# A change to a kernel

A Trainium2 kernel in raw Bass. Each change is traced through the code before it is run; then its result is given, and at the end why.

## The inputs

From the reference program:

~~~python
D_MODEL = 1024
BATCH = 1
SEQ = 1024
DEPTH = 2
GRID_W = 64
N_HEADS = 16
HEAD_DIM = D_MODEL // N_HEADS
NA_ROWS = 8
NA_COLS = 16
NA_QCOLS = NA_COLS
NA_KCOLS = 2 * NA_COLS
GQA_KV_HEADS = 4
GQA_GROUP = N_HEADS // GQA_KV_HEADS
Q_BLOCK = 128
ROPE_THETA = 10000.0
ROPE_PAIRS = HEAD_DIM // 4
N_GROUPS = 4
EXPERTS_PER_GROUP = 8
N_EXPERTS = N_GROUPS * EXPERTS_PER_GROUP
TOP_K = 2
D_EXPERT = D_MODEL // 2
MOE_BLOCK = 128
N_MIXERS = 2
N_NA_LAYERS = (DEPTH + 1) // 2
N_GQA_LAYERS = DEPTH // 2
DEEPNORM_ALPHA = (2 * DEPTH) ** 0.25
DEEPNORM_BETA = (8 * DEPTH) ** -0.25
ADA_INIT = 0.2
LN_EPS = 1e-5
RMS_EPS = 1e-6
DEPTH_2 = 1
CHUNK = 64
MLA_WIDTH = D_MODEL // 2
MLA_V_DIM = 64
MLA_HEADS = MLA_WIDTH // MLA_V_DIM
MLA_QK_NOPE = 64
MLA_QK_ROPE = 32
MLA_Q_RANK = D_MODEL // 4
MLA_KV_RANK = D_MODEL // 8
GDN_WIDTH = D_MODEL // 4
GDN_HEAD_DIM = 64
GDN_HEADS = GDN_WIDTH // GDN_HEAD_DIM
GDN_CONV = 4
POOL_WIDTH = D_MODEL - MLA_WIDTH - GDN_WIDTH
POOL_GROUPS = 4
def setup_inputs(seed=0):
    out = dict(first_inputs(seed))
    for name, value in second_inputs(seed + 1).items():
        if name != "x":
            out[name + "_2"] = value
    return out
def setup_inputs(seed=0):
    import zlib
    import numpy as np
    out = dict(_drawn_inputs(seed))
    spreads = {}
    factors = {'ada_b': 3.514,
     'na_rpb': 5.571,
     'gqa_q_norm': 8.0,
     'gqa_k_norm': 8.0,
     'moe_b_group': 5.332,
     'moe_b_expert': 4.68,
     'mla_q_norm_2': 8.0,
     'mla_kv_norm_2': 7.638,
     'gdn_a_log_2': 3.067,
     'gdn_out_norm_2': 19.689,
     'pool_scale_2': 10.57,
     'router_b_group_2': 28.07,
     'router_b_expert_2': 6.434}
    for name, (base, spread) in spreads.items():
        noise = np.random.default_rng([zlib.crc32(name.encode()), seed]).standard_normal(out[name].shape)
        drawn = base * np.exp(spread * noise) if base else spread * noise
        out[name] = __import__('jax').numpy.asarray(drawn.astype(out[name].dtype))
    for name, factor in factors.items():
        out[name] = (out[name] * factor).astype(out[name].dtype)
    return out
~~~

## The kernel

This version passes the check below. Parts that the changes do not touch are left out, as marked.

~~~python
import math
from contextlib import ExitStack
import numpy as np
import concourse.bass as bass
from concourse import mybir
P = 128
F32 = mybir.dt.float32
I32 = mybir.dt.int32
U32 = mybir.dt.uint32
ALU = mybir.AluOpType
ACT = mybir.ActivationFunctionType
AX = mybir.AxisListType
ds = bass.ds
S = 1024
D = 1024
TILES = S // P
GRID_W = 64
HEAD = 64
# ... lines 19 to 25 stand in the diff
NEG = -1e30
FULL_BIAS = 15 * GRID_W
# ... lines 28 to 36 left out
    def sb(self, name, shape, dt=F32):
        return self.stack.enter_context(self.nc.sbuf_tensor(f"{self.name}_{name}", shape, dt))
    def ps(self, name, shape, dt=F32):
        return self.stack.enter_context(self.nc.psum_tensor(f"{self.name}_{name}", shape, dt))
    def sem(self, name):
        self.sems.append(self.nc.alloc_semaphore(f"{self.name}_{name}"))
        return self.sems[-1]
    def credit(self, pool, sems, source):
        spare = self.sb("spare", [1, 16])
        for sem in sems:
# ... lines 47 to 58 left out
def keep_clock(pe, bank, ident, count):
    wide = ident[:, :].unsqueeze(1).to_broadcast([P, 4, P])
    for _ in range(count):
        pe.matmul(bank[:, :].rearrange("p (m n) -> p m n", n=P), ident[:, :], wide, start=True, stop=True)
# ... lines 63 to 75 left out
def pair_attention(nc, name, qT, kT, v, oT, ident, ahead, *, heads, kv_heads):
    PAIRS, SHARE = heads // 2, heads // kv_heads
# ... lines 78 to 88 left out
        turn = [st.ps(f"turn{b}", [P, 512]) for b in range(TURN)]
# ... lines 90 to 205 left out
def front(nc, name, a, w, mods, table, spread_table, keep, qT, kT, v):
    KC, CW, QW, RING, BANKS, LEAD = D // P, 512, 2048, 4, 4, 2
    QUARTERS = len(mods) * (6 * D // QW)
    STEPS, ITEMS = KC * (QUARTERS - 1), 48
    H, R, C = a["na_rpb"].shape[1:]
    wv = w.rearrange("(c p) n -> p c n", p=P)
    xT = a["x_turned"].rearrange("(c p) s -> p c s", p=P)
# ... lines 213 to 230 left out
        w_in = [st.sem(f"w_in{j}") for j in range(2)]
# ... lines 232 to 442 left out
def neighbour_pairs(nc, name, a, spread_table, qT, kT, v, flat, ident, raw, w_out, ahead):
    H, PAIRS = 16, 8
# ... lines 445 to 455 left out
        turn = [st.ps(f"turn{e}", [P, 512]) for e in range(2)]
# ... lines 457 to 589 left out
    def step(ins):
        count[0] += 1
        ins.then_inc(sem, 1)
        eng.wait_ge(sem, base + count[0])
    return step
def last_norm(nc, name, x, given, alpha, x_out, pairs, gates, ident):
    HALF, DEEP = D // 2, 4
# ... lines 597 to 599 left out
        xt, first, second = (st.sb(n, [P, TILES, D]) for n in ("xt", "first", "second"))
# ... lines 601 to 705 left out
        ident = a["kept_ident"]
        wt = st.sb("wt", [P, KC, W])
        g, b, bs, gs = given
# ... lines 709 to 717 left out
        turn = [st.ps(f"turn{j}", [P, 512]) for j in range(TURN)]
        warmed, t_in, tables, shaping = (st.sem(n) for n in ("warmed", "t_in", "tables", "shaping"))
        w_in = [st.sem(f"w_in{c}") for c in range(GROUPS)]
# ... lines 721 to 727 left out
        parts = ((0, HQ), (HQ, NH))
# ... lines 729 to 937 left out
        ident = a["kept_ident"]
        wt = st.sb("wt", [P, KC, W])
        uq, ukv = st.sb("uq", [P, 2, MH * DK]), st.sb("ukv", [P, MH, 2, HEAD])
        g, b, bs, gs = given
# ... lines 942 to 953 left out
        turn = [st.ps(f"turn{j}", [P, 512]) for j in range(TURN)]
        up = [st.ps(f"up{j}", [P, 512]) for j in range(2)]
        warmed, t_in, u_in, shaping = (st.sem(n) for n in ("warmed", "t_in", "u_in", "shaping"))
        w_in = [st.sem(f"w_in{c}") for c in range(GROUPS)]
# ... lines 958 to 1230 left out
def latent_attention(nc, name, qT, kT, v_dram, ident, ahead, *, heads, dk, taps, shifted):
    PAIRS = heads // 2
# ... lines 1233 to 1248 left out
        turn = [st.ps(f"turn{b}", [P, 512]) for b in range(TURN)]
# ... lines 1250 to 1398 left out
    sources = row(mod, part), ln_g.partition_broadcast(P), ln_b.partition_broadcast(P), row(mod_next, part_next), row(mod_next, part_next + 1)
    return list(zip(given, sources)) + [(wr, w_router.rearrange("(c p) n -> p c n", p=P))]
def out_norm(nc, name, weight_of, wr, given, x, alpha, x_out, h_out, keep, srcT, place=lambda k: k, room=None, x_room=None):
    KC, HALF, TURN = D // P, D // 2, 3
    R = wr.shape[2]
    gate, g, b, shift, scale = given
    with Stage(nc, name) as st:
        ident, lg = keep["ident"], keep["raw"]
# ... lines 1407 to 1411 left out
        turn = [st.ps(f"turn{j}", [P, 512]) for j in range(TURN)]
# ... lines 1413 to 1418 left out
        order, fills = [], {}
# ... lines 1420 to 1423 left out
        with st.block() as block:
# ... lines 1425 to 1497 left out
            def _(dve):
# ... lines 1499 to 1503 left out
                for t in range(TILES):
# ... lines 1505 to 1525 left out
                    dve.sem_inc(x_ready, 1)
# ... lines 1527 to 1537 stand in the diff
                      + [P * (pairs + LONE + i) for i in range(R - top0)])
        self.cap = [HALF_P] * SMALL + [96] * (LONE + SPLIT) + [P] * (R - top0)
        self.cap[-1] += P * tops
        self.stair = [96.0 if split0 <= r < top0 else 0.0 for r in range(R)]
        pair = [(i, [(2 * i, 0, HALF_P), (2 * i + 1, HALF_P, HALF_P)]) for i in range(pairs)]
# ... lines 1543 to 1549 stand in the diff
        first, last = {}, {}
        for n, (_, parts) in enumerate(self.blocks):
            for r, _, _ in parts:
                first.setdefault(r, n)
# ... lines 1554 to 1564 stand in the diff
            for r, _, _ in self.blocks[i][1]:
                if first[r] == i:
                    home = min(homes[m], key=lambda s: free[s])
                    for s, matrix in enumerate(matrices[m], home):
                        uses[s] += 1
                        self.units.append((matrix, r, s, before[s]))
                        self.place[matrix, r] = s, uses[s]
                        free[s], before[s] = turns.index((m, last[r])), (m, last[r])
SMALL, GROUP = 16, 3
def mixture(nc, name, keep, bt, constants, h, wg, wu, wd, pairs, layer, row_table, gate_row, ahead, layout):
    F = wg.shape[-1]
    KC, FC = D // P, F // P
    UNIT = KC * F
    RING, SPILL_BLOCKS, TURNS = layout.slots, layout.spill, layout.spill // GROUP
    G, E, T, X = N_GROUPS, PER_GROUP, TILES, N_EXPERTS
    by_expert = lambda w: w.rearrange("l e (p c) f -> (l e) p (c f)", p=P)
    sources = {"g": by_expert(wg), "u": by_expert(wu), "d": by_expert(wd)}
# ... lines 1582 to 1588 stand in the diff
    DEEP = 4 if layout.joint else 3
    ident, cst, raw, tok_id = (keep[n] for n in ("ident", "cst", "raw", "tok_id"))
    with Stage(nc, name) as st:
        sb = st.sb
        x, xT = sb("x", [P, DEEP, D]), sb("xT", [P, 2, KC, P])
        below = xT[:, 1].rearrange("p k s -> p (k s)")[:, 0:SPILL_BLOCKS * X].rearrange("p (b n) -> p b n", n=X)
        w = sb("w", [P, RING, UNIT])
        sg, hid, hidT, yt = sb("sg", [P, 2, F]), sb("hid", [P, 2, F]), sb("hidT", [P, FC, P]), sb("yt", [P, 2, D])
        at_pos = yt[:, :, :].rearrange("p e (n q) -> p (e n) q", q=P)
        gate = keep["flat"][:, 0:D]
        list_room = Room(keep["flat"][:, D:])
# ... lines 1600 to 1606 stand in the diff
        hot = [in_hid(f"hot{k}", [P, T, E]) for k in range(2)]
        diff, ediff, den, gt = sb("diff", [P, T]), sb("ediff", [P, T]), sb("den", [P, T]), keep["gates"]
        oh, numbered = listed("oh", [P, 2, T, X]), listed("numbered", [P, 2, T, X])
        both, upto, sums = listed("both", [P, T, X]), listed("upto", [P, T, X]), in_hid("sums", [P, X])
        key, order, cnt, own_key = in_sg("key", [P, X]), sb("order", [X, 1]), in_sg("cnt", [P, X]), sb("own_key", [X, 1])
        lower, by_rank, ranked, number_of = in_sg("lower", [X, X]), in_sg("by_rank", [X, X]), in_sg("ranked", [X, X]), sb("number_of", [X, 1])
        picks, pos, rank = listed("picks", [P, 2, T, X]), in_hid("pos", [P, 2, T]), listed("rank", [P, T, X])
# ... lines 1614 to 1619 left out
        pf_spill, due = in_hid("pf_spill", [P, SPILL_BLOCKS]), in_hid("due", [P, TURNS])
        pl, ps, turns = sb("pl", [1, X], U32), sb("ps", [1, SPILL_BLOCKS], U32), sb("turns", [1, 1], U32)
# ... lines 1622 to 1638 stand in the diff
        done["g"] = done["u"] if layout.joint else st.sem("g_done")
        up_of = [gp[j][:, F:2 * F] if layout.joint else up[j][:, 0:F] for j in range(2)]
        ht_done, sg_done, hid_done, ht_cp = (st.sem(n) for n in ("ht_done", "sg_done", "hid_done", "ht_cp"))
        xh_done, x_cp, y_cp = ([st.sem(f"{n}{e}") for e in range(2)] for n in ("xh_done", "x_cp", "y_cp"))
        so_x, so_t, so_w, so_gu, so_sg, so_hid, so_ht, so_hcp, so_dn, so_st, so_out = (
            st.sem(f"spill_{n}") for n in ("x", "t", "w", "gu", "sg", "hid", "ht", "hcp", "dn", "st", "out"))
        so_cp, so_y = ([st.sem(f"spill_{n}{e}") for e in range(2)] for n in ("cp", "y"))
        half = [slice(0, 4), slice(4, 8)]
# ... lines 1647 to 1652 stand in the diff
        wide = lambda v: v[:, :, :].rearrange("p t n -> p (t n)")
        flat = lambda v: v[:, :, :, :].rearrange("p k t n -> p (k t) n")
        both_k = lambda v: v.unsqueeze(1).to_broadcast([P, 2, T, X])
        def pieces(n):
            parts = layout.blocks[n][1]
            size = min(P if width == P else width & -width for _, _, width in parts)
            return [(r, slice(row + s, row + s + size)) for r, row, width in parts for s in range(0, width, size)]
        def spilled(eng):
            eng.wait_ge(d, at["spills"])
            return eng.value_load(turns[0:1, 0:1], min_val=0, max_val=TURNS)
        def copy_x(eng, copy, n, e):
            eng.wait_ge(xh_done[e], n + 1)
            bank = turn[(n + 1 + e) % 2] if n > 1 else turn[e]
            copy(xT[:, n % 2, half[e]], bank[:, :].rearrange("p (c s) -> p c s", c=4)).then_inc(x_cp[e], 1)
        def cols(e):
            return slice(e * 512, (e + 1) * 512)
        at = {}
        with st.block() as block:
            @block.vector
            def _(dve):
                step_ = steps(dve, d, 0)
                n = [0]
                def step(ins, tag=None):
                    step_(ins)
                    n[0] += 1
                    if tag:
                        at[tag] = n[0]
                def choose():
                    step(dve.tensor_tensor(lg[:, :, :], raw[:, :, :], over_t(bt[:, :]), ALU.add))
                    step(dve.tensor_reduce(m[:, :], lg[:, :, 0:G], AX.X, ALU.max))
                    step(dve.tensor_tensor(gs[:, :, :], lg[:, :, 0:G], col(m[:, :], G), ALU.subtract), "gs")
# ... lines 1684 to 1699 left out
                    step(dve.tensor_tensor(both[:, :, :].rearrange("p t (g e) -> p t g e", g=G), chosen, by_group(first[:, :, :]), ALU.mult), "both")
# ... lines 1701 to 1703 left out
                    for t in range(1, T - 1):
                        step(dve.tensor_tensor(upto[:, t:t + 1], upto[:, t - 1:t], both[:, t:t + 1], ALU.add), "upto")
# ... lines 1706 to 1731 stand in the diff
                    step(dve.tensor_scalar(second[:, 0:LISTED], ri_ps[:, 0:LISTED], float(S), float(S), ALU.is_ge, ALU.mult))
                    step(dve.tensor_tensor(ri[:, 0:LISTED], ri_ps[:, 0:LISTED], second[:, 0:LISTED], ALU.subtract), "rows")
# ... lines 1734 to 1765 left out
                    step(dve.tensor_copy(ps[:, :], pf_spill[0:1, :]), "owners")
# ... lines 1767 to 1781 left out
                def product(n):
                    dve.wait_ge(sg_done, n + 1)
# ... lines 1784 to 1793 stand in the diff
                with dve.Fori(0, TURNS) as turn_no:
                    with dve.If(turn_no < spills):
                        for j in range(GROUP):
                            i = turn_no * GROUP + j
# ... lines 1798 to 1813 stand in the diff
                        copy_x(dve, dve.tensor_copy, n_ + 1, 0)
                    for e in range(2):
                        weigh_y(n_ - 1, e)
                for e in range(2):
                    weigh_y(N - 1, e)
            @block.sync
# ... lines 1820 to 1825 stand in the diff
                def load(m_, r, slot, before):
                    expert = sp.value_load(pl[0:1, r:r + 1], min_val=0, max_val=LAYERS_EXPERTS - 1)
# ... lines 1828 to 1834 stand in the diff
                    with sp.If(turn_no < spills):
                        for j in range(GROUP):
                            i = turn_no * GROUP + j
                            sp.wait_ge(d, at["owners"])
                            expert = sp.value_load(ps[0:1, ds(i, 1)], min_val=0, max_val=LAYERS_EXPERTS - 1)
                            sp.wait_ge(so_dn, i + 1)
                            for s, m_ in zip(spare, "gud"):
                                sp.dma_start(w[:, s], sources[m_][ds(expert, 1)].rearrange("a p n -> (a p) n")).then_inc(so_w, 16)
# ... lines 1843 to 1845 left out
                sp.wait_ge(d, at["gates"])
# ... lines 1847 to 1850 left out
                for j in range(2):
# ... lines 1852 to 1876 stand in the diff
                for k in range(2):
                    for t in range(T):
                        pool.indirect_dma_start(out=row_table, out_offset=bass.IndirectOffsetOnAxis(ap=pu[:, k, t:t + 1], axis=0),
                                                in_=tok_id[:, k, t:t + 1], in_offset=None).then_inc(t_st, 16)
                pool.wait_ge(t_st, 16 * 2 * T)
                with nc.allow_non_contiguous_dma(reason="one token number per row"):
                    pool.dma_start(goal[:, LISTED:], row_table[LISTED * P:ROWS * P, :].rearrange("(b p) o -> p (b o)", p=P)).then_inc(spill_in, 16)
                pool.wait_ge(spill_in, 16)
                pool.tensor_copy(number_f, goal[:, LISTED:]).then_inc(sorted_out, 1)
                pool.wait_ge(sorted_out, 1)
                pool.tensor_scalar(second[:, LISTED:], number_f, float(S), -float(S), ALU.is_ge, ALU.mult).then_inc(sorted_out, 1)
                pool.wait_ge(sorted_out, 2)
                pool.tensor_tensor(number_f, number_f, second[:, LISTED:], ALU.add).then_inc(sorted_out, 1)
                pool.wait_ge(sorted_out, 3)
                pool.tensor_copy(ri[:, LISTED:], number_f).then_inc(sorted_out, 1)
                pool.wait_ge(sorted_out, 4)
                spills = spilled(pool)
                with pool.Fori(0, TURNS) as turn_no:
                    with pool.If(turn_no < spills):
                        for j in range(GROUP):
                            i = turn_no * GROUP + j
                            pool.wait_ge(so_dn, i + 1)
                            pool.tensor_copy(rcol[:, :], ri[:, ds(i + N, 1)]).then_inc(picked, 1)
                            pool.tensor_copy(gcol[:, :], goal[:, ds(i + N, 1)]).then_inc(picked, 1)
                            held(pool, st.marks, picked, i * 2 + 2)
                            pool.indirect_dma_start(out=yt[:, 1], out_offset=None, in_=h,
                                                    in_offset=bass.IndirectOffsetOnAxis(ap=rcol[:, :], axis=0),
# ... lines 1904 to 1919 left out
            def _(pe):
                def count():
                    pe.wait_ge(a_in, 48)
                    pe.wait_ge(d, at["sums"])
                    pe.matmul(cnt_ps[:, 0:X], ones[:, :], sums[:, :], start=True, stop=True)
                    pe.matmul(cnt_ps[0:X, X:X + 1], sums[:, :], ones[:, 0:1], start=True, stop=True).then_inc(counted, 1)
                    pe.matmul(rank_ps[:, 0:T * X], tri[:, :], wide(both), start=True, stop=False)
                    pe.wait_ge(d, at["upto"])
                    pe.matmul(rank_ps[:, X:T * X], ones[:, :], wide(upto)[:, 0:(T - 1) * X], start=False, stop=True).then_inc(rank_done, 1)
                def plan():
# ... lines 1930 to 1935 stand in the diff
                        last = pe.matmul(table_ps[0:X, 0:P], flat(numbered)[:, i], at_pos[:, i], start=i == 0, stop=i == 2 * T - 1)
                    last.then_inc(table_done, 1)
                    pe.wait_ge(d, at["table"])
                    pairs, lone = SMALL // 2, layout.lone
# ... lines 1940 to 1943 left out
                    if lone:
                        pe.matmul(ri_ps[0:HALF_P, pairs:pairs + lone], table[:, 0:HALF_P], by_rank[:, SMALL:split0], start=True, stop=True)
                        pe.matmul(ri_ps[HALF_P:96, pairs:pairs + lone], table[:, HALF_P:96], by_rank[:, SMALL:split0], start=True, stop=True)
# ... lines 1947 to 1952 stand in the diff
                    last.then_inc(tab_done, 1)
                def turn_x(n):
                    pe.wait_ge(x_in[n % DEEP], 16 * (n // DEEP + 1))
                    for e in range(2):
                        if n == 1:
                            pe.wait_ge(x_cp[e], 1)
                        elif n and e == 0:
                            pe.wait_ge(x_cp[1], n)
                        elif n:
                            pe.wait_ge(ht_cp, n - 1)
                        bank = turn[(n + 1 + e) % 2] if n > 1 else turn[e]
                        for c in range(4):
                            last = pe.transpose(bank[:, c * P:(c + 1) * P], x[:, n % DEEP, 4 * e + c:D:KC], ident[:, :])
                        last.then_inc(xh_done[e], 1)
                def arrived(m_, n):
                    for r, _, _ in layout.blocks[n][1]:
                        slot, use = place_of[m_, r]
                        pe.wait_ge(w_in[slot], 16 * use)
                def gate_up(n):
                    j = n % 2
                    for e in range(2):
                        pe.wait_ge(x_cp[e], n + 1)
                    if n >= 2:
                        pe.wait_ge(hid_done, n - 1)
                    if layout.joint:
                        arrived("g", n)
                        arrived("u", n)
                        for k in range(KC):
                            for r, part in pieces(n):
                                home = place_of["g", r][0]
                                last = pe.matmul(gp[j][part, :].rearrange("p (m f) -> p m f", m=2), xT[:, j, k, part], w[:, home:home + 2, k * F:(k + 1) * F],
                                                 start=k == 0, stop=k == KC - 1)
                        last.then_inc(done["u"], 1)
                    else:
                        for m_, acc in (("g", gp[j]), ("u", up[j])):
                            arrived(m_, n)
                            for k in range(KC):
                                for r, part in pieces(n):
                                    last = pe.matmul(acc[part, 0:F], xT[:, j, k, part], w[:, place_of[m_, r][0], k * F:(k + 1) * F],
                                                     start=k == 0, stop=k == KC - 1)
                            last.then_inc(done[m_], 1)
                def turn_hid(n):
                    pe.wait_ge(hid_done, n + 1)
# ... lines 1996 to 2002 left out
                def down(n):
# ... lines 2004 to 2008 left out
                    for k in range(FC):
                        for e in range(2):
                            for r, part in pieces(n):
                                last = pe.matmul(yp[e][part, :], hidT[:, k, part],
                                                 w[:, place_of["d", r][0], k * D + e * 512:k * D + (e + 1) * 512], start=k == 0, stop=k == FC - 1)
                    last.then_inc(done["d"], 1)
# ... lines 2015 to 2023 stand in the diff
                        for j in range(GROUP):
# ... lines 2025 to 2033 left out
                            for k in range(KC):
                                pe.matmul(gp[0][:, 0:F], xT[:, 0, k], w[:, spare[0], k * F:(k + 1) * F], start=k == 0, stop=k == KC - 1)
                                last = pe.matmul(up[0][:, 0:F], xT[:, 0, k], w[:, spare[1], k * F:(k + 1) * F], start=k == 0, stop=k == KC - 1)
# ... lines 2037 to 2043 stand in the diff
                                pe.wait_ge(so_y[e], i + 1)
                            for k in range(FC):
                                for e in range(2):
# ... lines 2047 to 2055 stand in the diff
                    turn_hid(n - 1)
                    if n + 1 < N:
# ... lines 2058 to 2062 left out
            def _(act):
                act_copy = lambda o, i_: act.activation(o, i_, ACT.Copy)
                def silu(n):
                    act.wait_ge(done["g"], n + 1)
                    act.activation(sg[:, n % 2], gp[n % 2][:, 0:F], ACT.Silu).then_inc(sg_done, 1)
                def copy_hid(n):
                    act.wait_ge(ht_done, n + 1)
                    act_copy(hidT[:, :, :], turn[n % 2][:, 0:FC * P].rearrange("p (c s) -> p c s", c=FC)).then_inc(ht_cp, 1)
                act.dma_start(gate, gate_row.partition_broadcast(P)).then_inc(gate_in, 16)
                act.wait_ge(d, at["gs"])
                act.activation(ge[:, :, :], gs[:, :, :], ACT.Exp).then_inc(e_done, 1)
                act.wait_ge(d, at["diff"])
                act.activation(ediff[:, :], diff[:, :], ACT.Exp).then_inc(e_done, 1)
                act.wait_ge(rank_done, 1)
                act_copy(wide(rank), rank_ps[:, 0:T * X]).then_inc(rank_cp, 1)
                act.wait_ge(planned, 1)
                act_copy(ranked[:, :], tab_ps[0:X, 3 * X:4 * X]).then_inc(ranked_cp, 1)
# ... lines 2080 to 2085 stand in the diff
                        for j in range(GROUP):
                            i = turn_no * GROUP + j
# ... lines 2088 to 2099 stand in the diff
                    copy_hid(n - 1)
                    if n + 1 < N:
# ... lines 2102 to 2105 left out
POOL_WINDOWS = (2, 4, 8, 16)
GDN_H = 4
GDN_W = GDN_H * HEAD
GDN_TAPS = 4
GDN_HELD = {"early": [11776], "z": [TILES, GDN_W], "square": [6, P], "small": [8, 64], "ab": [TILES, 2 * GDN_H], "al": [GDN_H], "dtb": [GDN_H], "og": [64]}
def gdn_loads(held, padded, first, first_ab, first_z, conv_w, a_log, dt_bias, out_gain, a):
    W, H = GDN_W, GDN_H
    early = held["early"]
# ... lines 2114 to 2116 left out
    for s in range(GDN_TAPS):
        loads.append((early[:, 6144 + s * 3 * W:6144 + (s + 1) * 3 * W], conv_w[s].partition_broadcast(P)))
        for t in range(2):
            at = (t * GDN_TAPS + s) * 3 * W
            loads.append((early[:, at:at + 3 * W], padded[t * P + s:(t + 1) * P + s, first:first + 3 * W]))
    return loads
def gdn_views(held, flat):
    W = GDN_W
    early = held["early"]
# ... lines 2126 to 2130 left out
def gdn(nc, name, padded, first, a, mixT, room, flat_room, held, past_keys, keys, dec, pooled, w_pool, ahead):
    H, W = GDN_H, GDN_W
    G, STEPS = len(POOL_WINDOWS), TILES // 2
    HALF = TILES // 2
    LEVELS = 6
    N = 2 * TILES
    C = 64
    with Stage(nc, name) as st:
        sb = st.sb
        early, z, square, small, ab, al, dtb, og = (held[n] for n in ("early", "z", "square", "small", "ab", "al", "dtb", "og"))
# ... lines 2141 to 2148 left out
        X, XT, tt = (mid[:, n * 2048:(n + 1) * 2048].rearrange("p (n w) -> p n w", w=C) for n in range(3))
# ... lines 2150 to 2158 left out
        dec, at = dec.rearrange("p (n w) -> p n w", w=C), past_keys[:, 6:8, :].rearrange("p h (n w) -> p (h n) w", w=C)
# ... lines 2160 to 2167 left out
        ident = a["kept_ident"]
        ident2, upper, masks = small[:, 0], small[:, 1], small[:, 2:]
# ... lines 2170 to 2176 stand in the diff
        ps = st.ps("ps", [P, 8, 512])
        su_v, su_a, su_p, dec_ready, gl_ready, z_ready = (st.sem(n) for n in ("su_v", "su_a", "su_p", "dec_ready", "gl_ready", "z_ready"))
# ... lines 2179 to 2181 left out
        pair = lambda n: [st.sem(f"{n}{f}") for f in range(2)]
# ... lines 2183 to 2407 left out
                def silu(t):
                    act.activation(qkv[:, t], homes[t], ACT.Silu).then_inc(silu_done, 1)
                    act.wait_ge(silu_done, t + 1)
                    if t >= 2:
                        act.wait_ge(summed, t - 1)
                    act.activation(sq[:, t % 2], qkv[:, t, 0:2 * W], ACT.Square).then_inc(squared, 1)
# ... lines 2414 to 2536 left out
                def product(f, base, left, right):
                    for i in range(16):
                        for c in range(2):
                            n = 16 * f + i
                            last = pe.matmul(ps[half(c), base + i // 8, i % 8 * C:(i % 8 + 1) * C], left[half(c), n],
                                             right[half(c)] if right is ident2 else right[half(c), n], start=True, stop=True)
                    return last
# ... lines 2544 to 2701 left out
    order = column_order()
# ... lines 2703 to 2727 left out
    step = 8 * (d - 1) + c - p % 8
    inner, edge = row & (step >= -8) & (step < 8), row & (step == step)
    return np.stack([np.where(m, 0.0, -NEG).reshape(P, -1) for m in (inner, edge)], axis=1).astype(np.float32)
def host_constants():
    f32 = np.float32
    part = np.arange(P)
    moe = [np.arange(N_GROUPS, 0, -1), np.arange(PER_GROUP, 0, -1), P * np.arange(TILES), np.arange(N_EXPERTS)]
    moe = [np.tile(np.concatenate(moe), (P, 1)), part[:, None], part[:, None] + P * np.arange(TILES)[None, :] - UNUSED_ROW]
    for tops in range(2):
# ... lines 2737 to 2742 stand in the diff
        "na_masks": window_masks(),
        "ones": np.ones((P, P), f32),
        "tri": (part[:, None] < part[None, :]).astype(f32),
        "moe_const": moe.astype(f32),
        "across": np.tile(part, (P, 1)).astype(f32),
# ... lines 2748 to 2755 left out
        keep = {"ident": tile("ident", [P, P]), "cst": tile("cst", [P, a["moe_const"].shape[1]]),
                "tok_id": tile("tok_id", [P, 2, TILES], U32), "gates": tile("gates", [P, 2, TILES]), "flat": tile("flat", [P, 43 * P])[:, :], "raw": tile("raw", [P, TILES, N_GROUPS + N_EXPERTS]),
                "bias": [tile(f"bias{i}", [P, N_GROUPS + N_EXPERTS]) for i in range(3)]}
        stages(nc, a, out, keep)
def stages(nc, a, out, keep):
# ... lines 2761 to 2771 left out
    for number, bias in enumerate((a["b_router"][0], a["b_router"][1], a["b_router_2"][0])):
# ... lines 2773 to 2786 left out
    def moe(name, number, h, w_gate, w_up, w_down, layer, gate_row, rows_behind, tops=0):
# ... lines 2788 to 2818 left out
    with nc.sbuf_tensor("mixT", [P, D // P, S], F32) as mixT:
        with nc.sbuf_tensor("k2", [P, MH, S], F32) as k2:
# ... lines 2821 to 2823 left out
            with ExitStack() as around:
                past_values = Room(keep["flat"][:, 4096:])
                held = {n: past_values.take([P] + GDN_HELD[n]) for n in ("square", "small", "ab", "og")}
                held.update({n: around.enter_context(nc.sbuf_tensor(f"gdn_{n}", [P] + shape, F32)) for n, shape in GDN_HELD.items() if n not in held})
# ... lines 2828 to 2830 left out
                keys, dec = (around.enter_context(nc.sbuf_tensor(f"gdn_{n}", [P, size], F32)) for n, size in (("keys", 6144), ("dec", 2048)))
# ... lines 2832 to 2865 left out
~~~

## The check

Each version is built for the chip and then run in the instruction-level simulator with its race detector on. The run must end, and the outputs must be finite and agree with the reference within bounds. A version can fail by a data race, a semaphore race, a deadlock, NaN or inf, wrong values, a read of memory that it has not written, or a refusal by the build. The simulator fills memory that was never written with NaN and refuses most reads of bytes that still belong to an earlier tile. The race detector takes semaphore waits and drains, with what follows from them, as order. Queue order serves between TensorE's matmuls and transposes, except in the row-tile case below; on another engine it does not order a compute instruction's write after an earlier compute instruction's read, whatever the distance. It also counts as data races, when nothing orders them, two engines on one PSUM bank and 32-partition quadrant, reads included; two matmuls from different row tiles of one tiling mode into one bank and quadrant; and two Pool instructions in which different Q7 cores both read or both write the same 16 partitions, the cores being counted from each operand's start partition. A wait on an engine's compute instruction covers its earlier compute instructions. Most reads of SBUF or PSUM bytes last written under another tensor's name are refused, padding included.

## Change 1, to the kernel above

~~~diff
--- before.py
+++ after.py
@@ -19,7 +19,7 @@
 N_GROUPS = 4
 PER_GROUP = 8
 N_EXPERTS = N_GROUPS * PER_GROUP
-ROW_BLOCKS = 43
+ROW_BLOCKS = 46
 UNUSED_ROW = 4096
 LN_EPS = 1e-5
 RMS_EPS = 1e-6
@@ -1527,11 +1527,12 @@
                     shaped(dve.tensor_tensor(h[:, j], xn[:, j], scale, ALU.mult))
                     last_step(dve.tensor_tensor(h[:, j], h[:, j], shift, ALU.add))
 HALF_P = P // 2
+PINS = 21, 22
 class Layout:
     def __init__(self, tops, slots, joint=False):
         pairs, self.tops, self.slots, self.joint = SMALL // 2, tops, slots, joint
         R = N_EXPERTS
-        self.spill = 21
+        self.spill = 24
         self.lone, self.split = LONE, SPLIT = 9, 3
         split0, top0 = SMALL + LONE, SMALL + LONE + SPLIT
         self.start = ([HALF_P * r for r in range(SMALL)] + [P * (pairs + i) for i in range(LONE)] + [P * (pairs + SPLIT * i) + 96 for i in range(SPLIT)]
@@ -1543,7 +1544,8 @@
         lone = [(pairs + i, [(SMALL + i, 0, 96), (split0 + i // SPLIT, 96, 32)]) for i in range(LONE)]
         large = [(pairs + LONE + i, [(top0 + i, 0, P)]) for i in range(R - top0)]
         second = [(large[-1][0] + 1 + i, [(R - 1, 0, P)]) for i in range(tops)]
-        self.blocks = (large[0:1] + pair[0:1] + lone[0:3] + pair[1:3] + large[3:4] + second + pair[3:4] + lone[3:6] + pair[4:5] + large[1:2] + pair[5:6]
+        self.pinned = [r for _, parts in large[0:2] for r, _, _ in parts]
+        self.blocks = (large[0:2] + pair[0:1] + lone[0:3] + pair[1:3] + large[3:4] + second + pair[3:4] + lone[3:6] + pair[4:6]
                        + lone[6:9] + pair[6:7] + large[2:3] + pair[7:8])
         self.N = len(self.blocks)
         self.listed = self.N - tops
@@ -1554,11 +1556,15 @@
                 last[r] = n
         if joint:
             matrices, homes = {"u": "gu", "d": "d"}, {"u": range(0, 2 * slots // 3, 2), "d": range(2 * slots // 3, slots)}
-            order = lambda n: (("u", n), ("d", n - 1))
+            up, down = ["u"], ["d"]
         else:
             matrices, homes = {m: m for m in "gud"}, {m: range(slots) for m in "gud"}
-            order = lambda n: (("g", n), ("u", n), ("d", n - 1))
-        turns = [(m, i) for n in range(self.N + 1) for m, i in order(n) if 0 <= i < self.N]
+            up, down = ["g", "u"], ["d"]
+        pinned = range(len(self.pinned))
+        turns = [(m, i) for i in pinned for m in up] + [(m, i) for i in pinned for m in down]
+        for n in range(len(self.pinned), self.N + 1):
+            turns += [(m, n) for m in up if n < self.N] + [(m, n - 1) for m in down if n - 1 not in pinned]
+        self.early = 3 * len(self.pinned)
         free, uses, before = [-1] * slots, [0] * slots, [None] * slots
         self.units, self.place = [], {}
         for m, i in turns:
@@ -1582,7 +1588,10 @@
     LAYERS_EXPERTS = wg.shape[0] * X
     place_of, N, LISTED = layout.place, layout.N, layout.listed
     ROWS = N + SPILL_BLOCKS
-    AHEAD = 2 * RING // 3
+    EARLY, AHEAD = layout.early, 2 * RING // 3
+    PINNED = len(layout.pinned)
+    group_of, place_in = PINS[0] // PER_GROUP, PINS[0] % PER_GROUP
+    assert [p // PER_GROUP for p in PINS] == [group_of] * PINNED and [p - PINS[0] for p in PINS] == list(range(PINNED))
     taken = {slot for _, _, slot, _ in layout.units[:AHEAD]}
     spare = [s for s in range(RING) if s not in taken][:3]
     BASE = N * P
@@ -1600,7 +1609,7 @@
         sg_room, hid_room = (Room(v[:, :, :].rearrange("p j f -> p (j f)")) for v in (sg, hid))
         listed, in_sg, in_hid = (lambda _, shape, r=r: r.take(shape) for r in (list_room, sg_room, hid_room))
         lg = listed("lg", [P, T, G + X])
-        m, gs, ge, gsum, gprob = sb("m", [P, T]), sb("gs", [P, T, G]), sb("ge", [P, T, G]), sb("gsum", [P, T]), sb("gprob", [P, T])
+        m, gs, ge, gsum, gprob = sb("m", [P, T]), listed("gs", [P, T, G]), listed("ge", [P, T, G]), sb("gsum", [P, T]), sb("gprob", [P, T])
         gfirst, og = in_hid("gfirst", [P, T, G]), in_hid("og", [P, T, G])
         sel, le, le2 = listed("sel", [P, T, G, E]), listed("le", [P, T, E]), listed("le2", [P, T, E])
         first, best = listed("first", [P, T, E]), [in_hid(f"best{k}", [P, T]) for k in range(2)]
@@ -1622,17 +1631,22 @@
         tri, ones, across = listed("tri", [P, P]), listed("ones", [P, P]), in_sg("across", [P, P])
         empty = sb("empty", [P, ROW_BLOCKS], U32)
         ri, goal, rcol, gcol = sb("ri", [P, ROWS], U32), sb("goal", [P, ROWS], U32), sb("rcol", [P, 1], U32), sb("gcol", [P, 1], U32)
+        pin_of = [in_hid(f"pin_of{k}", [P, T, PINNED]) for k in range(2)]
+        pin_row, pin_second = in_hid("pin_row", [P, PINNED]), in_hid("pin_second", [P, PINNED])
+        pin_ri, pin_goal = sb("pin_ri", [P, PINNED], U32), sb("pin_goal", [P, PINNED], U32)
         second, number_f = listed("second", [P, ROWS]), listed("number_f", [P, ROWS - LISTED])
         turn = [st.ps(f"turn{b}", [P, 512]) for b in range(2)]
         gp, up = ([st.ps(f"{n}{j}", [P, 512]) for j in range(2)] for n in ("gp", "up"))
         yp = [st.ps(f"yp{e}", [P, 512]) for e in range(2)]
         rank_ps, cnt_ps, plan_ps, table_ps, ri_ps, tab_ps = gp[0], gp[1], up[0], up[1], yp[0], yp[1]
+        pin_ps = ri_ps, table_ps
         d, e_done, a_in, filled, e_set, t_st, spill_in, gate_in, ahead_in, sorted_out = (
             st.sem(n) for n in ("d", "e_done", "a_in", "filled", "e_set", "t_st", "spill_in", "gate_in", "ahead_in", "sorted_out"))
         counted, rank_done, planned, table_done, ri_done, tab_done = (
             st.sem(n) for n in ("counted", "rank_done", "planned", "table_done", "ri_done", "tab_done"))
         rank_cp, ranked_cp, tab_cp = (st.sem(n) for n in ("rank_cp", "ranked_cp", "tab_cp"))
         zeroed, picked = st.sem("zeroed"), st.sem("picked")
+        pin_done = [st.sem(f"pin_done{i}") for i in range(PINNED)]
         x_in, stored = [st.sem(f"x_in{j}") for j in range(DEEP)], [st.sem(f"stored{j}") for j in range(2)]
         w_in = [st.sem(f"w_in{j}") for j in range(RING)]
         done = {m_: st.sem(f"{m_}_done") for m_ in ("u", "d")}
@@ -1647,6 +1661,7 @@
         rank_g, rank_e = cst[:, 0:G], cst[:, G:G + E]
         thr, number, own = cst[:, 12:12 + T], cst[:, 20:20 + X], cst[:, 52:53]
         shift = cst[:, 67:67 + 2 * T].rearrange("p (k t) -> p k t", k=2)
+        own_keyed, keyed, ranks = cst[:, 83:84], cst[:, 84:84 + X], cst[:, 84 + X:84 + 2 * X]
         starts_of, caps_of, stairs_of = (cst[0:X, 61 + 3 * layout.tops + n:62 + 3 * layout.tops + n] for n in range(3))
         over_t = lambda v: v.unsqueeze(1).to_broadcast([P, T, v.shape[1]])
         col = lambda v, n: v.unsqueeze(2).to_broadcast([P, T, n])
@@ -1706,26 +1721,46 @@
                     step(dve.tensor_tensor(diff[:, :], best[1][:, :], best[0][:, :], ALU.subtract), "diff")
                 def rank_experts():
                     dve.wait_ge(counted, 1)
-                    step(dve.scalar_tensor_tensor(key[:, :], cnt_ps[:, 0:X], float(X), number, ALU.mult, ALU.add))
-                    step(dve.scalar_tensor_tensor(own_key[:, :], cnt_ps[0:X, X:X + 1], float(X), own[0:X, :], ALU.mult, ALU.add))
+                    step(dve.scalar_tensor_tensor(key[:, :], cnt_ps[:, 0:X], float(X), keyed, ALU.mult, ALU.add))
+                    step(dve.scalar_tensor_tensor(own_key[:, :], cnt_ps[0:X, X:X + 1], float(X), own_keyed[0:X, :], ALU.mult, ALU.add))
                     step(dve.tensor_scalar(lower[:, :], key[0:X, :], own_key[:, :], None, ALU.is_lt))
                     step(dve.tensor_reduce(order[:, :], lower[:, :], AX.X, ALU.add))
-                    step(dve.tensor_scalar(by_rank[:, :], number[0:X, :], order[:, :], None, ALU.is_equal), "by_rank")
+                    step(dve.tensor_scalar(by_rank[:, :], ranks[0:X, :], order[:, :], None, ALU.is_equal), "by_rank")
                     step(dve.tensor_copy(cnt[:, :], cnt_ps[:, 0:X]))
+                def number_pins():
+                    for k in range(2):
+                        step(dve.tensor_tensor(pin_of[k][:, :, :], hot[k][:, :, place_in:place_in + PINNED],
+                                               shift[:, k].unsqueeze(2).to_broadcast([P, T, PINNED]), ALU.mult))
+                    step(dve.tensor_tensor(pin_of[0][:, :, :], pin_of[0][:, :, :], pin_of[1][:, :, :], ALU.add))
+                    step(dve.tensor_tensor(pin_of[0][:, :, :], pin_of[0][:, :, :], og[:, :, group_of:group_of + 1].to_broadcast([P, T, PINNED]), ALU.mult))
+                def place_pin(i):
+                    if i == 0:
+                        dve.wait_ge(rank_cp, 1)
+                        dve.wait_ge(a_in, 48)
+                    step(dve.tensor_tensor(xT[:, i], across[:, :].unsqueeze(1).to_broadcast([P, T, P]),
+                                           rank[:, :, PINS[i]].unsqueeze(2).to_broadcast([P, T, P]), ALU.is_equal), f"pin{i}")
+                def list_pin(i):
+                    column = slice(i, i + 1)
+                    dve.wait_ge(pin_done[i], 1)
+                    step(dve.tensor_scalar(pin_row[:, column], pin_ps[i][:, 256:257], float(UNUSED_ROW), None, ALU.add))
+                    step(dve.tensor_scalar(pin_second[:, column], pin_row[:, column], float(S), float(S), ALU.is_ge, ALU.mult))
+                    step(dve.tensor_tensor(pin_ri[:, column], pin_row[:, column], pin_second[:, column], ALU.subtract), f"pin_rows{i}")
+                    step(dve.tensor_copy(pin_goal[:, column], pin_row[:, column]), f"pin_goals{i}")
                 def list_rows():
                     for k in range(2):
                         step(dve.tensor_tensor(oh[:, k].rearrange("p t (g e) -> p t g e", g=G), og[:, :, :].unsqueeze(3).to_broadcast([P, T, G, E]),
                                                hot[k][:, :, :].unsqueeze(2).to_broadcast([P, T, G, E]), ALU.mult))
                     dve.wait_ge(planned, 1)
                     step(dve.tensor_copy(pl[:, :], plan_ps[0:1, 0:X]), "plan")
-                    dve.wait_ge(rank_cp, 1)
+                    for i in range(1, PINNED):
+                        list_pin(i)
                     step(dve.tensor_tensor(picks[:, :, :, :], oh[:, :, :, :], both_k(rank[:, :, :]), ALU.mult))
                     step(dve.tensor_reduce(pos[:, :, :].rearrange("p k t -> p (k t)"), flat(picks), AX.X, ALU.add))
-                    dve.wait_ge(a_in, 48)
                     step(dve.tensor_tensor(at_pos, across[:, :].unsqueeze(1).to_broadcast([P, 2 * T, P]),
                                            pos[:, :, :].rearrange("p k t -> p (k t)").unsqueeze(2).to_broadcast([P, 2 * T, P]), ALU.is_equal))
                     step(dve.tensor_tensor(numbered[:, :, :, :], oh[:, :, :, :],
                                            shift.unsqueeze(3).to_broadcast([P, 2, T, X]), ALU.mult), "numbered")
+                def turn_lists():
                     dve.wait_ge(table_done, 1)
                     step(dve.tensor_scalar(table[:, :], table_ps[0:X, 0:P], float(UNUSED_ROW), None, ALU.add), "table")
                     dve.wait_ge(ri_done, 1)
@@ -1784,10 +1819,17 @@
                     dve.wait_ge(done["u"], n + 1)
                     dve.tensor_tensor(hid[:, n % 2], sg[:, n % 2], up_of[n % 2], ALU.mult).then_inc(hid_done, 1)
                 choose()
+                number_pins()
                 rank_experts()
+                for i in range(PINNED):
+                    place_pin(i)
+                list_pin(0)
                 list_rows()
                 count_spills()
+                turn_lists()
+                copy_x(dve, dve.tensor_copy, 0, 0)
                 place_rows()
+                product(0)
                 for e in range(2):
                     dve.sem_inc(so_y[e], 1)
                 spills = spilled(dve)
@@ -1798,16 +1840,14 @@
                             dve.wait_ge(so_t, i + 1)
                             dve.tensor_copy(xT[:, 0, half[0]], turn[0][:, :].rearrange("p (c s) -> p c s", c=4)).then_inc(so_cp[0], 1)
                             dve.wait_ge(so_sg, i + 1)
-                            dve.tensor_tensor(hid[:, 0], sg[:, 0], up[0][:, 0:F], ALU.mult).then_inc(so_hid, 1)
+                            dve.tensor_tensor(hid[:, 1], sg[:, 1], up[0][:, 0:F], ALU.mult).then_inc(so_hid, 1)
                             dve.wait_ge(so_st, i * 16 + 16)
                             dve.wait_ge(so_dn, i + 2)
                             for e in range(2):
                                 dve.tensor_tensor(yt[:, 0, cols(e)], yp[e][:, :], gate[:, cols(e)], ALU.mult).then_inc(so_y[e], 1)
                 held(dve, st.marks, so_st, spills * (16 * GROUP) + 16)
-                copy_x(dve, dve.tensor_copy, 0, 0)
+                copy_x(dve, dve.tensor_copy, 1, 0)
                 weigh_rows()
-                product(0)
-                copy_x(dve, dve.tensor_copy, 1, 0)
                 for n_ in range(1, N):
                     product(n_)
                     if n_ + 1 < N:
@@ -1820,6 +1860,8 @@
             def _(sp):
                 for dst, src in zip((tri, ones, across), constants):
                     sp.dma_start(dst[:, :], src).then_inc(a_in, 16)
+                for m_, r, slot, _ in layout.units[:EARLY]:
+                    sp.dma_start(w[:, slot], sources[m_][layer * X + PINS[layout.pinned.index(r)]]).then_inc(w_in[slot], 16)
                 sp.wait_ge(e_set, 1)
                 sp.dma_start(row_table.rearrange("(p b) o -> p (b o)", p=P), empty[:, :]).then_inc(filled, 16)
                 sp.wait_ge(d, at["plan"])
@@ -1828,7 +1870,7 @@
                     if before is not None:
                         sp.wait_ge(done[before[0]], before[1] + 1)
                     sp.dma_start(w[:, slot], sources[m_][ds(expert, 1)].rearrange("a p n -> (a p) n")).then_inc(w_in[slot], 16)
-                for unit in layout.units[:AHEAD]:
+                for unit in layout.units[EARLY:AHEAD]:
                     load(*unit)
                 spills = spilled(sp)
                 with sp.Fori(0, TURNS) as turn_no:
@@ -1852,25 +1894,31 @@
                     sp.wait_ge(stored[j], 16 * ((N + 1 - j) // 2))
             @block.gpsimd
             def _(pool):
+                def column(n, general, pinned):
+                    b = layout.blocks[n][0]
+                    return pinned[:, n:n + 1] if n < PINNED else general[:, b:b + 1]
                 def gather(n):
                     if n >= DEEP:
                         pool.wait_ge(xh_done[1], n - DEEP + 1)
-                    b = layout.blocks[n][0]
                     pool.indirect_dma_start(out=x[:, n % DEEP], out_offset=None, in_=h,
-                                            in_offset=bass.IndirectOffsetOnAxis(ap=ri[:, b:b + 1], axis=0),
+                                            in_offset=bass.IndirectOffsetOnAxis(ap=column(n, ri, pin_ri), axis=0),
                                             bounds_check=S - 1, oob_is_err=False).then_inc(x_in[n % DEEP], 16)
                 def scatter(n):
                     for e in range(2):
                         pool.wait_ge(y_cp[e], n + 1)
-                    b = layout.blocks[n][0]
-                    pool.indirect_dma_start(out=pairs, out_offset=bass.IndirectOffsetOnAxis(ap=goal[:, b:b + 1], axis=0),
+                    if n < PINNED:
+                        pool.wait_ge(d, at[f"pin_goals{n}"])
+                    pool.indirect_dma_start(out=pairs, out_offset=bass.IndirectOffsetOnAxis(ap=column(n, goal, pin_goal), axis=0),
                                             in_=yt[:, n % 2], in_offset=None,
                                             bounds_check=2 * S - 1, oob_is_err=False).then_inc(stored[n % 2], 16)
                 pool.memset(empty[:, :], UNUSED_ROW).then_inc(e_set, 1)
                 pool.memset(x[:, :, :], 0.0).then_inc(zeroed, 1)
                 pool.wait_ge(zeroed, 1)
+                for n in range(PINNED):
+                    pool.wait_ge(d, at[f"pin_rows{n}"])
+                    gather(n)
                 pool.wait_ge(d, at["rows"])
-                for n in range(DEEP):
+                for n in range(PINNED, DEEP):
                     gather(n)
                 pool.wait_ge(filled, 16)
                 pool.wait_ge(d, at["places"])
@@ -1930,6 +1978,11 @@
                     pe.wait_ge(d, at["by_rank"])
                     pe.matmul(plan_ps[0:1, 0:X], number_of[:, :], by_rank[:, :], start=True, stop=True)
                     pe.matmul(tab_ps[0:X, 3 * X:4 * X], by_rank[:, :], ident[0:X, 0:X], start=True, stop=True).then_inc(planned, 1)
+                def list_pin(i):
+                    pe.wait_ge(d, at[f"pin{i}"])
+                    for t in range(T):
+                        last = pe.matmul(pin_ps[i][:, 256:257], xT[:, i, t], pin_of[0][:, t, i:i + 1], start=t == 0, stop=t == T - 1)
+                    last.then_inc(pin_done[i], 1)
                 def list_rows():
                     pe.wait_ge(d, at["numbered"])
                     for i in range(2 * T):
@@ -1947,6 +2000,7 @@
                         for s in range(3):
                             pe.matmul(ri_ps[96:P, pairs + s:pairs + lone:3], table[:, 32 * s:32 * s + 32], by_rank[:, split0:top0], start=True, stop=True)
                     pe.matmul(ri_ps[:, pairs + lone:LISTED], table[:, :], by_rank[:, top0:], start=True, stop=True).then_inc(ri_done, 1)
+                def rank_tables():
                     pe.wait_ge(ranked_cp, 1)
                     for i, v in enumerate((starts_of, caps_of, stairs_of)):
                         last = pe.matmul(tab_ps[:, i * X:(i + 1) * X], v.to_broadcast([X, P]), ranked[:, :], start=True, stop=True)
@@ -2015,9 +2069,16 @@
                 keep_clock(pe, turn[0], ident, 4)
                 count()
                 plan()
-                keep_clock(pe, turn[0], ident, 5)
+                list_pin(0)
+                rank_tables()
+                for i in range(1, PINNED):
+                    list_pin(i)
+                keep_clock(pe, turn[0], ident, 3)
                 list_rows()
                 pe.sem_inc(so_dn, 1)
+                turn_x(0)
+                gate_up(0)
+                pe.wait_ge(hid_done, 1)
                 spills = spilled(pe)
                 with pe.Fori(0, TURNS) as turn_no:
                     with pe.If(turn_no < spills):
@@ -2037,7 +2098,7 @@
                             last.then_inc(so_gu, 1)
                             pe.wait_ge(so_hid, i + 1)
                             for c in range(FC):
-                                last = pe.transpose(gp[1][:, c * P:(c + 1) * P], hid[:, 0, c:F:FC], ident[:, :])
+                                last = pe.transpose(gp[1][:, c * P:(c + 1) * P], hid[:, 1, c:F:FC], ident[:, :])
                             last.then_inc(so_ht, 1)
                             pe.wait_ge(so_hcp, i + 1)
                             for e in range(2):
@@ -2047,9 +2108,6 @@
                                     last = pe.matmul(yp[e][:, :], hidT[:, k], w[:, spare[2], k * D + e * 512:k * D + (e + 1) * 512],
                                                      start=k == 0, stop=k == FC - 1)
                             last.then_inc(so_dn, 1)
-                keep_clock(pe, turn[0], ident, 4)
-                turn_x(0)
-                gate_up(0)
                 turn_x(1)
                 for n in range(1, N):
                     gate_up(n)
@@ -2080,6 +2138,9 @@
                 act.wait_ge(tab_done, 1)
                 act_copy(tab[:, :, :].rearrange("p i n -> p (i n)"), tab_ps[:, 0:3 * X]).then_inc(tab_cp, 1)
                 act.sem_inc(so_st, 16)
+                copy_x(act, act_copy, 0, 1)
+                act.wait_ge(d, at["owners"])
+                silu(0)
                 spills = spilled(act)
                 with act.Fori(0, TURNS) as turn_no:
                     with act.If(turn_no < spills):
@@ -2088,12 +2149,10 @@
                             act.wait_ge(so_t, i + 1)
                             act_copy(xT[:, 0, half[1]], turn[1][:, :].rearrange("p (c s) -> p c s", c=4)).then_inc(so_cp[1], 1)
                             act.wait_ge(so_gu, i + 1)
-                            act.activation(sg[:, 0], gp[0][:, 0:F], ACT.Silu).then_inc(so_sg, 1)
+                            act.activation(sg[:, 1], gp[0][:, 0:F], ACT.Silu).then_inc(so_sg, 1)
                             act.wait_ge(so_ht, i + 1)
                             act_copy(hidT[:, :, :], gp[1][:, 0:FC * P].rearrange("p (c s) -> p c s", c=FC)).then_inc(so_hcp, 1)
                 held(act, st.marks, so_st, spills * (16 * GROUP) + 16)
-                copy_x(act, act_copy, 0, 1)
-                silu(0)
                 copy_x(act, act_copy, 1, 1)
                 for n in range(1, N):
                     silu(n)
@@ -2170,7 +2229,7 @@
         ea = sb("ea", [P, H])
         pre, mag, rel, lnp, gg, eb, beta, gc, eg, kdf, nbe = (
             sb(n, [P, TILES, H]) for n in ("pre", "mag", "rel", "lnp", "gg", "eb", "beta", "gc", "eg", "kdf", "nbe"))
-        glx = sb("glx", [P, 2, TILES * H])
+        glx = early[:, 6144:6144 + 2 * TILES * H].rearrange("p (c n) -> p c n", c=2)
         spot = lambda n, size: room[:, :, :].rearrange("p t n -> p (t n)")[:, n * TILES * H:(n + size) * TILES * H].rearrange("p (t h) -> p t h", t=TILES)
         ms, inv, rn = (spot(2 * n, 2) for n in range(3))
         ms2, inv2, rn2 = (spot(n, 1) for n in range(6, 9))
@@ -2737,6 +2796,12 @@
         layout = Layout(tops, 18)
         moe += [np.pad(np.array(v), (0, P - N_EXPERTS))[:, None] for v in (layout.start, layout.cap, layout.stair)]
     moe += [part[:, None] + P * np.arange(TILES)[None, :] - UNUSED_ROW + k * S for k in range(2)]
+    above = np.array([2.0 ** (17 + PINS.index(e)) if e in PINS else 0.0 for e in range(N_EXPERTS)])
+    free = N_EXPERTS - len(PINS)
+    pinned = Layout(0, 18).pinned
+    others = iter(range(free))
+    ranks = [free + pinned.index(r) if r in pinned else next(others) for r in range(N_EXPERTS)]
+    moe += [np.pad(above + np.arange(N_EXPERTS), (0, P - N_EXPERTS))[:, None], np.tile(above + np.arange(N_EXPERTS), (P, 1)), np.tile(ranks, (P, 1))]
     moe = np.concatenate(moe, axis=1)
     return {
         "ident": np.eye(P, dtype=f32),
~~~

### Trace

1. Hunks in order.
 - `ROW_BLOCKS` 43→46, `spill` 21→24, new `PINS = 21, 22`.
 - Block order now opens with `large[0:2]`. `turns` lists pinned g/u/d first, and `self.early` is 6.
 - `mixture`: `EARLY`, `PINNED`, `gs`/`ge` moved to `listed`, and new `pin_of`, `pin_row`, `pin_second`, `pin_ri`, `pin_goal`, `pin_ps = ri_ps, table_ps` and `pin_done`.
 - Constants: columns 83, 84:116 and 116:148.
 - DVE: keyed ranking, `number_pins`, `place_pin`, `list_pin`, `turn_lists` split off, and `copy_x(0)`/`product(0)` moved ahead of the spills.
 - SP: six early weight loads. Pool: pinned gathers and scatters.
 - PE: `list_pin`, `rank_tables` split off, `turn_x(0)`/`gate_up(0)` before the spills.
 - ACT: `copy_x(0)`/`silu(0)` before the spills. Spills now use `hid[:, 1]` and `sg[:, 1]`.
 - `gdn`: `glx` becomes a view in `early`.

2. Layout. With SMALL 16, LONE 9 and SPLIT 3, `top0` = 28 and there are four large blocks. The new list has 2+1+3+2+1+tops+1+3+2+3+1+1+1 = 21+tops blocks, with pairs 0..7 and large 0,1,3,2 each present once. ROWS is 45 or 46, so `ROW_BLOCKS` = 46 is enough. `below` needs 24*32 = 768 of the 1024 elements in `xT[:, 1]`.

3. Constants: 4+8+8+32 = 52, +1 = 53, +8 = 61, +6 = 67, +16 = 83. Then `own_keyed` is 83, `keyed` is 84:116 and `ranks` is 116:148. All agree with the order of `moe +=`.

4. Ranking. A key is at most 1024*32+31 = 32799, below 2^17. Expert 21 adds 2^17 and 22 adds 2^18, so all stay exact in fp32. Their orders are 30 and 31. `pinned` is ranks 28 and 29, and `ranks[28]` = 30, `ranks[29]` = 31. The other 30 ranks get 0..29, so `by_rank` remains a permutation and block 0 holds expert 21, matching the static load `PINS[layout.pinned.index(r)]`.

5. Pinned list. 21//8 = 22//8 = 2 and `place_in` = 5. `pin_of` holds shift·hot·og, zero where the token did not choose the expert. `xT[:, i]` is one-hot of the rank (T = KC = 8, so shapes agree). The product over eight t gives row−4096, or 0 when a place is empty; adding 4096 gives k*1024+token or 4096. Empty: `pin_second` = 1024, `pin_ri` = 3072 > 1023, skipped; `pin_goal` = 4096 > 2047, skipped. Values are right.

6. Does `pin_ps` collide? Pin 0 uses yp[0] column 256. DVE reads it in `list_pin(0)`, and PE next writes yp[0] only after `at["table"]`, later on DVE. Pin 1 uses up[1]. DVE reads it inside `list_rows` before the tag `numbered`, and PE writes `table_ps` only after `pe.wait_ge(d, at["numbered"])`. `rank_tables` writes yp[1], a different bank. Closed.

7. `xT` reuse. `place_pin(1)` writes `xT[:, 1]` and PE reads it. `place_rows` may write `below` there only after DVE has passed `dve.wait_ge(pin_done[1], 1)`. `xT[:, 0]` is rewritten by both copiers after `xh_done`, which follows PE's `list_pin(0)`; a wait on an engine's compute instruction covers its earlier compute instructions.

8. Deadlock at the front? PE `count` gives `rank_done`, ACT `rank_cp`, DVE `pin0`, PE `pin_done[0]`. `ranked_cp` needs only `planned`, already issued. PE then reaches `pin1`, which DVE produces without waiting on PE again. DVE then reaches `numbered`; PE makes the table; DVE's `turn_lists` follows `count_spills`, whose table comes from ACT after `tab_done`, now earlier on PE. `turn_x(0)` needs `x_in[0]` = 16, from Pool after `pin_rows0`. No cycle.

9. Weight slots. Non-joint order is g0,u0,g1,u1,d0,d1; joint is (g,u)0,(g,u)1,d0,d1. Both give six units with `before` None, in distinct slots. With 18 joint slots, twelve ahead take 0..9, 12 and 13, so `spare` is 10, 11, 14. A nine-slot ring would have AHEAD = 6 and spares 6, 7, 8. In that ring u2's second part waits on g0, block 3 on u0, g1, u1 and d0, and d2 on d1 then g2. PE runs gate_up(1), down(0), gate_up(2), down(1), gate_up(3), down(2), so each awaited use precedes the need. Closed.

10. Block 0 before the spills. `gate_up(0)` writes gp[0] and up[0]; `rank_ps` was read by ACT before `copy_x`, `plan_ps` by DVE before `copy_x`, and `x_cp` orders both. `pe.wait_ge(hid_done, 1)` holds the spill matmuls until `silu(0)` and `product(0)` have read. After that spills use `xT[:, 0]`, gp[0], up[0], gp[1] and `hid[:, 1]`; `hid[:, 0]` survives for `turn_hid(0)`. `turn_x(1)` writes turn banks after the spill copies PE already needed.

11. Scratch under `sg` and `hid`. `by_rank` in `sg` is read by PE in `list_rows`, before `done["g"]` that `silu(0)` awaits. `across` is read before `at["owners"]` if the counting step sets that tag. Does `place_rows` read anything in `sg`? Those lines are left out. `product(0)` follows `place_rows` on DVE, with each `step` waited. `weigh_rows` now follows `product(0)`; of the printed gate operands, `diff`, `ediff`, `den` and `gprob` are own tensors. No printed line shows a conflict.

12. Space. `cst` grows by 260 bytes; `gs` and `ge` free 256, `glx` frees 256 in `gdn`. With padding to 32 bytes, 332→592 becomes 352→608, exactly 256. Two small pin tensors remain in the mixture. The total cannot be formed. In the rooms, printed `hid` takes sum to about 350 of at least 512 floats if F is 256.

13. `glx` lies at `early[:, 6144:6208]`, over the first tap weights. `conv_w` is loaded there, so a write before the convolution's last read would be a fault. The writer and readers are left out; the name is the same tensor and the region was written. Open, not shown wrong.

14. Pool: `scatter(n)` for pinned blocks waits `pin_goals`, gathers wait `pin_rows`, and `x` was zeroed first. SP's early loads write fresh slots that no one reads before `w_in`.

15. Weighing: every printed new access has an order. The riskiest is `silu(0)`/`product(0)` over the scratch rooms, closed by `act.wait_ge(d, at["owners"])` and DVE order as far as printed; `glx` is the other unseen risk. The forecast is a pass.

Verdict before the run: it passes the check (chance of passing: 75 in 100).

### Result

The version passed the check.

## Why change 1 passed

A near version failed with a data race:

~~~text
PsumBankConflict: PSUM bank conflict (core 0): DVE READ(m0_yp0) and the earlier PE WRITE(m0_yp0) both use PSUM bank 6, partitions 0-31, and nothing orders them: the earlier instruction is PE instruction #1693 and engine DVE is only synchronized with PE instructions through #1684.
Prior Instruction I-7194 :  PE Matmult out=[dt.float32@m0_yp0_set+65:[[512, 128], [1, 1]]] in=[dt.float32@m0_hid_set+411:[[1024, 128], [1, 1]], dt.float32@m0_xT_set+1664:[[2048, 128], [1, 128]]] start_tensor_calc=False stop_tensor_calc=False tile_size=(128, 128) tile_position=(0, 0) 
[cut]
~~~

From that version to this one:

~~~diff
--- before.py
+++ after.py
@@ -1640,4 +1640,5 @@
         yp = [st.ps(f"yp{e}", [P, 512]) for e in range(2)]
         rank_ps, cnt_ps, plan_ps, table_ps, ri_ps, tab_ps = gp[0], gp[1], up[0], up[1], yp[0], yp[1]
+        pin_ps = ri_ps, table_ps
         d, e_done, a_in, filled, e_set, t_st, spill_in, gate_in, ahead_in, sorted_out = (
             st.sem(n) for n in ("d", "e_done", "a_in", "filled", "e_set", "t_st", "spill_in", "gate_in", "ahead_in", "sorted_out"))
@@ -1742,5 +1743,5 @@
                     column = slice(i, i + 1)
                     dve.wait_ge(pin_done[i], 1)
-                    step(dve.tensor_scalar(pin_row[:, column], ri_ps[:, HALF_P + i:HALF_P + i + 1], float(UNUSED_ROW), None, ALU.add))
+                    step(dve.tensor_scalar(pin_row[:, column], pin_ps[i][:, 256:257], float(UNUSED_ROW), None, ALU.add))
                     step(dve.tensor_scalar(pin_second[:, column], pin_row[:, column], float(S), float(S), ALU.is_ge, ALU.mult))
                     step(dve.tensor_tensor(pin_ri[:, column], pin_row[:, column], pin_second[:, column], ALU.subtract), f"pin_rows{i}")
@@ -1981,5 +1982,5 @@
                     pe.wait_ge(d, at[f"pin{i}"])
                     for t in range(T):
-                        last = pe.matmul(ri_ps[:, HALF_P + i:HALF_P + i + 1], xT[:, i, t], pin_of[0][:, t, i:i + 1], start=t == 0, stop=t == T - 1)
+                        last = pe.matmul(pin_ps[i][:, 256:257], xT[:, i, t], pin_of[0][:, t, i:i + 1], start=t == 0, stop=t == T - 1)
                     last.then_inc(pin_done[i], 1)
                 def list_rows():
~~~

DVE issues `place_pin(0)`, `place_pin(1)` and then `list_pin(0)`. PE's `list_pin(1)` waits only for `at["pin1"]`, which comes before the DVE read of pin 0, so PE may write pin 1's sums while DVE reads pin 0's. `pin_ps = ri_ps, table_ps` keeps this safe: pin 0 is in `yp[0]` and pin 1 in `up[1]`, two different PSUM banks.

The near version put both in `ri_ps`, at columns `HALF_P + i`. Its message names a PE write at `m0_yp0_set+65`, which is 64 + 1, with `m0_xT_set+1664` = 1024 + 5·128. That is `list_pin(1)` at t = 5. DVE was synchronized through #1684. If that is the last pin 0 matmul, the three matmuls of `rank_tables` and six of pin 1 give #1693. The DVE side is cut, so it is likely the `pin_row` read of `list_pin(0)`. Different columns do not help: the check and the PSUM page both count bank and 32-partition quadrant.

The new bank is free as well. DVE reads pin 1 before it tags `numbered`, and PE writes `table_ps` only after that tag. `yp[0]` is next written after `at["table"]`.

On a chip. No chip run of this version is shown, and a pass in the simulator leaves that open.

The trace in hindsight. Step 6 decided it: separate banks, with `numbered` and `at["table"]` ordering their reuse. It did not spell out the pairing of `list_pin(1)` with the read of pin 0, but step 8 noted that DVE produces `pin1` without waiting on PE again.

Step 12's "about 350" is loose: the printed `hid` takes sum to 324. Its 512 floats are right for an F of 256, the most that the joint layout's `gp[j][:, F:2 * F]` allows in a 512-column bank. In the mixture of the message a row of `hid` has 1024 floats, as the stride shows, so F is 512 there.

Steps 11, 12 and 13 left doubts on left-out lines: `place_rows`, the space total and the uses of `glx`. The pass settles all three for the simulator and build only. Step 9's nine-slot ring was an assumed size.

To carry over. When a small matmul result is parked in a borrowed PSUM bank and nothing orders the next one against the read of the first, check that the two are in different banks or 32-partition quadrants, since different columns do not separate them, and that the borrowed bank's next writer waits for the read.
